# A change to a kernel

A Trainium2 kernel in raw Bass. Each change is traced through the code before it is run; then its result is given, and at the end why.

## The inputs

From the reference program:

~~~python
D_MODEL = 2048
BATCH = 1
SEQ = 256
DEPTH = 1
EPS = 1e-6
SSD_WIDTH = D_MODEL // 2
SSD_HEAD_DIM = 64
SSD_HEADS = SSD_WIDTH // SSD_HEAD_DIM
SSD_GROUPS = 2
SSD_STATE = 128
SSD_CONV = 4
SSD_CHUNK = 128
ATT_WIDTH = D_MODEL - SSD_WIDTH
ATT_HEAD_DIM = 128
ATT_HEADS = ATT_WIDTH // ATT_HEAD_DIM
ATT_KV_HEADS = 4
IDX_HEADS = 16
IDX_HEAD_DIM = 64
IDX_TOPK_MAX = 256
Q_BLOCK = 128
D_FF = 4 * D_MODEL
MIX_WIDTH = SSD_WIDTH + ATT_WIDTH
DT_COL_SCALE = 0.1
N_Z = SSD_WIDTH
N_BC = SSD_GROUPS * SSD_STATE
CONV_CH = SSD_WIDTH + 2 * N_BC
N_DT = SSD_HEADS
N_Q = ATT_HEADS * ATT_HEAD_DIM
N_KV = ATT_KV_HEADS * ATT_HEAD_DIM
N_QI = IDX_HEADS * IDX_HEAD_DIM
N_KI = IDX_HEAD_DIM
N_WI = IDX_HEADS
IN_SIZES = (N_Z, CONV_CH, N_DT, N_Q, N_KV, N_KV, N_QI, N_KI, N_WI)
IN_WIDTH = N_Z + CONV_CH + N_DT + N_Q + 2 * N_KV + N_QI + N_KI + N_WI
N_MIXERS = 4
FOX_HEADS = 16
FOX_HEAD_DIM = D_MODEL // FOX_HEADS
LRU_WIDTH = 2688
LRU_BLOCKS = 16
CONV_WIDTH = 4
LRU_C = 8.0
def setup_inputs(seed=0):
    out = dict(first_inputs(seed))
    for name, value in second_inputs(seed + 1).items():
        if name != "x":
            out[name + "_2"] = value
    return out
def setup_inputs(seed=0):
    import zlib
    import numpy as np
    out = dict(_drawn_inputs(seed))
    spreads = {}
    factors = {'conv_b': 6.945,
     'g_ssd': 12.521,
     'g_q': 8.0,
     'g_k': 8.0,
     'g_kidx': 4.6,
     'g_mlp': 3.274,
     'fox_b_f_2': 24.48,
     'norm_g_2': 8.0}
    for name, (base, spread) in spreads.items():
        noise = np.random.default_rng([zlib.crc32(name.encode()), seed]).standard_normal(out[name].shape)
        drawn = base * np.exp(spread * noise) if base else spread * noise
        out[name] = __import__('jax').numpy.asarray(drawn.astype(out[name].dtype))
    for name, factor in factors.items():
        out[name] = (out[name] * factor).astype(out[name].dtype)
    return out
~~~

## The kernel

This version passes the check below. Parts that the changes do not touch are left out, as marked.

~~~python
from contextlib import ExitStack
import concourse.bass as bass
from concourse import mybir
P = 128
TOK = 256
NT = TOK // P
D = 2048
KT = D // P
EPS = 1e-6
NEG = -1e30
SSD_W, HEADS_S, HD_S, GROUPS, STATE, TAPS = 1024, 16, 64, 2, 128, 4
HPG = HEADS_S // GROUPS
CONV_CH = SSD_W + 2 * GROUPS * STATE
HEADS_A, KV_A, HD = 8, 4, 128
HEADS_I, HD_I = 16, 64
# ... lines 16 to 21 left out
C_V = C_K + KV_A * HD
C_QI = C_V + KV_A * HD
# ... lines 24 to 27 left out
HEADS_F = 16
F = 4 * D
HALF = F // 2
UP = HALF // 512
DOWN = D // 512
HT = HALF // P
# ... lines 34 to 36 left out
ALU = mybir.AluOpType
# ... lines 38 to 43 stand in the diff
    ctx = ExitStack()
    with ctx:
        def sem(name):
            return ctx.enter_context(nc.semaphore(name))
        def sb(name, shape, dt=F32):
            return ctx.enter_context(nc.sbuf_tensor(name, shape, dt))
        X = sb("X", [P, NT, D])
# ... lines 51 to 60 stand in the diff
            end = start
            for layer in layers:
                at = start
                for name, shape, dt in layer:
                    T[name] = nc.alloc_sbuf_tensor_at(name, shape, dt, offset=at)
                    size = 2 if dt == BF16 else 4
                    for n in shape[1:]:
                        size *= n
                    at += -(-size // 32) * 32
                end = max(end, at)
            assert end <= nc.sbuf_usable_end
            return end
        T = {}
# ... lines 74 to 80 stand in the diff
                            ("BM", [P, NT, GROUPS * STATE], F32), ("Y", [P, NT, SSD_W], F32),
# ... lines 82 to 88 stand in the diff
                    [("ST", [P, GROUPS, 512], F32)])
        at = region(at, [("U", [P, CONV_CH // P, TAPS - 1 + TOK], F32)],
                    [("Q", [P, NT, HEADS_A * HD], F32), ("K", [P, NT, KV_A * HD], F32)],
                    [("Z", [P, NT, SSD_W], F32)])
        at = region(at, [("QI", [P, HEADS_I // 2, TOK], F32), ("R", [P, 2, 512], F32)],
                    [("QT", [P, HEADS_A, TOK], F32), ("KTt", [P, KV_A, TOK], F32)])
        at = region(at, [("KI2", [P, NT, 2 * HD_I], F32), ("KIT", [P, TOK], F32), ("SC", [P, 3 * P], F32),
                         ("WK", [P, TOK], F32), ("GT", [P, TOK], F32), ("EQ", [P, TOK], F32),
# ... lines 97 to 104 stand in the diff
        region(at, [("FV", [P, NT, D], F32), ("PTf", [P, HEADS_F, 3 * P], F32), ("Lf", [P, 2, 3 * P], F32),
                    ("FS", [P, 10, NT * HEADS_F], F32), ("FB", [P, HEADS_F], F32),
                    ("NCB", [P, NT, HEADS_F], BF16), ("NC", [P, NT, 3 * HEADS_F], F32),
                    ("NCT", [3 * HEADS_F, TOK], BF16), ("OH", [3 * HEADS_F, HEADS_F], BF16),
# ... lines 109 to 120 stand in the diff
        bank = [ctx.enter_context(nc.psum_tensor(f"bank{i}", [P, 512], F32)) for i in range(8)]
        acc = [[bank[0], bank[1]], [bank[2], bank[3]]]
        side = bank[4:8]
        raw_landed = [sem(f"raw_landed{i}") for i in range(4)]
        hi_ready = sem("hi_ready")
        lo_ready = sem("lo_ready")
        chunk_used = sem("chunk_used")
# ... lines 128 to 134 stand in the diff
        narrow_low = sem("narrow_low")
        g1_landed = sem("g1_landed")
        vec_landed = sem("vec_landed")
        gs_landed = sem("gs_landed")
        fb_landed = sem("fb_landed")
        consts_ready = sem("consts_ready")
        pool_order = sem("pool_order")
        dve_order = sem("dve_order")
        act_order = sem("act_order")
        sum_ready = sem("sum_ready")
# ... lines 145 to 151 stand in the diff
        hl_ready = sem("hl_ready")
        out_stored = sem("out_stored")
        x_final = sem("x_final")
        step = {n: sem(n) for n in (
            "ki_var", "ki_std", "ki_rows", "scores_used",
            "qk_var", "qk_std", "qk_normed", "logits_ready", "exp_ready", "probs_ready",
# ... lines 158 to 165 stand in the diff
               ("k", C_K), ("q", C_Q), ("q", C_Q + 512),
# ... lines 167 to 173 left out
        B_WOUT, O_WOUT = B_WIN + len(WIN), O_WIN + len(WIN)
        B_M1, O_M1 = B_WOUT + DOWN, O_WOUT + DOWN
        B_HALF, O_HALF = UP + 2 * DOWN, UP + DOWN
        B_FOX, O_FOX = B_M1 + 2 * B_HALF, O_M1 + 2 * O_HALF
        B_FOUT, O_FOUT = B_FOX + len(FOX), O_FOX + len(FOX)
        B_M2, O_M2 = B_FOUT + DOWN, O_FOUT + DOWN
# ... lines 180 to 182 left out
        def use(name):
            uses[name] = (len(uses) % 4, len(uses) // 4)
# ... lines 185 to 210 left out
        for h in range(HEADS_F):
            FOX_AT[FOX_S + 2 * h].append(("S", 1, h))
# ... lines 213 to 218 stand in the diff
            for u in MIX_AT[n]:
                use(u)
# ... lines 221 to 226 left out
        for n in range(8):
            use(("xt", 3, n))
        def score_heads(g):
# ... lines 230 to 236 stand in the diff
        def wait_full(eng, name):
            b, n = uses[name]
            eng.wait_ge(side_full[b], n + 1)
        def wait_emptied(eng, name):
            b, n = uses[name]
            eng.wait_ge(side_free[b], n + 1)
        def wait_free(eng, name):
            b, n = uses[name]
            if n:
                eng.wait_ge(side_free[b], n)
        def full(ins, name):
            ins.then_inc(side_full[uses[name][0]], 1)
        def free(ins, name):
            ins.then_inc(side_free[uses[name][0]], 1)
# ... lines 251 to 257 left out
        def _(sp):
            def chunk(w, b, j, k0, col):
                if not (isinstance(b, int) and b == 0):
                    sp.wait_ge(chunk_used, 4 * b + j - 3)
                src = w[k0 * P:(k0 + 4) * P, col].rearrange("(k p) n -> p k n", p=P)
                sp.dma_start(raw[:, j, :, :], src).then_inc(raw_landed[j], 16)
            def panel(w, b, k0, col):
                for j in range(4):
                    chunk(w, b, j, k0 + 4 * j, slice(col, col + 512))
# ... lines 267 to 281 stand in the diff
                                chunk(w_a, b + 2 * i + s, j, 4 * j,
                                      bass.ds(half * HALF + 512 * (2 * i + s), 512))
                    panel(w_a, b + UP - 1, 0, half * HALF + 512 * (UP - 1))
# ... lines 285 to 327 stand in the diff
                pool.memset(t[:, :], 0.0).then_inc(pool_order, 1)
            def causal_select(t):
                for c in (0, 2 * P):
                    last = pool.affine_select(out=t[:, c:c + P], in_=t[:, c:c + P], compare_op=ALU.is_ge,
                                              fill=NEG, base=0, pattern=[[-1, P]], channel_multiplier=1)
                return last
            pool.memset(ident[:, :], 0.0).then_inc(pool_order, 1)
            causal(FMm)
            pool.memset(U[:, :, 0:TAPS - 1], 0.0).then_inc(pool_order, 1)
# ... lines 337 to 346 left out
            pool.dma_start(PR[0:48, :], conv_w[0].rearrange("j (i p) -> (j i) p", p=P)).then_inc(vec_landed, 16)
# ... lines 348 to 353 stand in the diff
            pool.dma_start(GS[:, :], g_ssd[0].unsqueeze(0).broadcast_to([P, SSD_W])).then_inc(gs_landed, 16)
# ... lines 355 to 371 left out
        def _(act):
            order = [0]
            def after(ins):
                order[0] += 1
                ins.then_inc(act_order, 1)
                act.wait_ge(act_order, order[0])
            def hi(b, j):
                act.wait_ge(raw_landed[j], landed(b, j))
                act.activation(wh[:, j, :, :], raw[:, j, :, :], ACT.Copy).then_inc(hi_ready, 1)
# ... lines 381 to 383 left out
            def take_quarter(m, q):
# ... lines 385 to 393 stand in the diff
                hi(b, 0)
# ... lines 395 to 444 left out
            def mlp(b0, o0, u0, which):
                def relu(u, o_par, k, b):
                    if k == 0:
                        act.wait_ge(chunk_used, 4 * b + 4)
                    act.wait_ge(hl_ready, 2 * u + k + 1)
                    act.activation(RB[:, k, :], acc[o_par][k][:, :], ACT.Relu)\
                       .then_inc(acc_freed[o_par][k], 1)
                def high(u, k, tile):
                    act.wait_ge(sq_ready, 2 * u + k + 1)
                    act.activation(hh[:, tile, :], RB[:, k, :].rearrange("p (f t) -> p f t", f=2), ACT.Copy)\
                       .then_inc(hh_ready, 1)
                def hidden(j, u, o_par, b, tile0):
                    if j < 2:
                        relu(u, o_par, j, b)
                    if j in (1, 2):
                        k = j - 1
                        at = tile0 + 2 * k
                        high(u, k, slice(at, at + 2) if isinstance(at, int) else bass.ds(at, 2))
                for half in range(2):
                    b, o, u = b0 + half * B_HALF, o0 + half * O_HALF, u0 + half * UP
                    for j in range(2 if half else 3, 4):
                        hi(b, j)
                    with act.Fori(0, UP // 2 - 1) as i:
                        for s in (1, 2):
                            for j in range(4):
                                hi(b + 2 * i + s, j)
                                hidden(j, u + 2 * i + s - 1, (o + s - 1) % 2, b + 2 * i + s - 1,
                                       4 * (2 * i + s - 1))
                    for j in range(4):
                        hi(b + UP - 1, j)
                        hidden(j, u + UP - 2, (o + UP - 2) % 2, b + UP - 2, 4 * (UP - 2))
                    for n in range(DOWN):
                        for j in range(8):
                            hi(b + UP + 2 * n + j // 4, j % 4)
                            if n == 0 and j < 3:
                                hidden(j, u + UP - 1, (o + UP - 1) % 2, b + UP - 1, 4 * (UP - 1))
                            if which == 4 and half == 0 and n == 0 and 3 <= j < 7:
                                squares(3, j - 3)
                            if half == 1 and n > 0 and j == 3:
                                squares(which, n - 1)
                            if half == 1 and n > 0 and j == 5 and which == 1:
                                take_quarter(2, n - 1)
                    last = b + UP + 2 * DOWN
# ... lines 488 to 502 stand in the diff
                    if t < NT - 1 or q < 3:
# ... lines 504 to 506 left out
            def dt_logs(T, asked, told):
                act.wait_ge(asked, 1)
                act.activation(T[:, 2, :], T[:, 1, :], ACT.Exp).then_inc(told, 1)
                act.wait_ge(asked, 2)
                act.activation(T[:, 4, :], T[:, 3, :], ACT.Ln).then_inc(told, 1)
# ... lines 512 to 553 left out
            def mix_side(n):
# ... lines 555 to 563 left out
                if n == 10:
                    wait_full(act, ("rbc", 0))
# ... lines 566 to 572 stand in the diff
                    act.activation(DTS[:, 8, 0:16], VB[:, 16:32], ACT.Exp).then_inc(step["dt_b"], 1)
# ... lines 574 to 738 left out
        def _(dve):
            order = [0]
            def after(ins):
                order[0] += 1
# ... lines 743 to 749 stand in the diff
                dve.wait_ge(xh_ready, sem_n)
                bk = side_bank(name)[:, :]
                dst = slice(2 * n, 2 * n + 2)
                ins = dve.tensor_tensor(XL[:, dst, :].rearrange("p k t -> p (k t)"), bk,
                                        XH[:, dst, :].bitcast(F32).rearrange("p k t -> p (k t)"), ALU.subtract)
                free(ins, name)
# ... lines 756 to 762 left out
            def inverse_root(m, n):
# ... lines 764 to 777 stand in the diff
                    low_quarter(m, 2)
# ... lines 779 to 786 stand in the diff
# ... lines 787 to 789 left out
            def log1p_exp(T, ready, done, n0):
                dve.wait_ge(done, n0 + 1)
                dve.tensor_scalar(T[:, 3, :], T[:, 2, :], 1.0, None, ALU.add).then_inc(ready, 1)
# ... lines 793 to 802 left out
            def add_panel(o, b, q, dst, scale=None, first=False):
                dve.wait_ge(chunk_used, 4 * b + 4)
                cols = slice(512 * q, 512 * q + 512)
                for t in range(NT):
# ... lines 807 to 809 left out
                    elif scale is not None:
                        ins = dve.scalar_tensor_tensor(out=dst[:, t, cols], in0=src, scalar=scale[:, t:t + 1],
# ... lines 812 to 870 left out
            def mlp(b0, o0, u0, dst, m):
# ... lines 872 to 886 left out
                for half in range(2):
# ... lines 888 to 890 left out
                    with dve.Fori(0, UP // 2 - 1) as i:
                        for s in (1, 2):
                            for j in range(4):
                                lo(b + 2 * i + s, j)
                                hidden(j, u + 2 * i + s - 1, (o + s - 1) % 2, i + (o + s - 1) // 2 + 1,
# ... lines 896 to 903 stand in the diff
                            lo(b + UP + 2 * n + j // 4, j % 4)
# ... lines 905 to 907 left out
                            if n > 0 and j == 1:
                                add_panel(o + UP + n - 1, b + UP + 2 * n - 1, n - 1, dst, scale,
# ... lines 910 to 921 stand in the diff
# ... lines 922 to 927 left out
            def summed(o):
                for t in range(NT):
                    dve.wait_ge(acc_freed[o % 2][t], o // 2 + 1)
                dve.engine_nop().then_inc(sum_ready, 1)
# ... lines 932 to 936 left out
            def narrow_rows(m):
# ... lines 938 to 943 left out
                free(ins, ("narrow_rows", m))
# ... lines 945 to 951 stand in the diff
                dve.tensor_scalar(SQS[:, 0:2], SQS[:, 0:2], 1.0 / HD_I, EPS, ALU.mult, ALU.add)\
# ... lines 953 to 1183 left out
                dve.tensor_tensor(T[:, 7, :], T[:, 6, :], T[:, 5, :], ALU.subtract).then_inc(step["lf_ready"], 1)
# ... lines 1185 to 1194 left out
                dve.tensor_tensor(p2, p2, p1, ALU.subtract).then_inc(step["nc_ready"], 1)
# ... lines 1196 to 1204 left out
            def fox_side(n):
# ... lines 1206 to 1217 left out
                if n >= 18 and n % 2 == 0:
                    attn_probs(1, (n - 18) // 2, Lf, FST)
# ... lines 1220 to 1239 stand in the diff
                for j in range(4):
# ... lines 1241 to 1259 left out
            for n in range(DOWN):
                for j in range(4):
# ... lines 1262 to 1265 left out
                            attn_low(h)
# ... lines 1267 to 1275 stand in the diff
            for k in range(2):
                dve.memset(RB[:, k, :], 0.0).then_inc(hl_ready, 1)
# ... lines 1278 to 1291 left out
            def fox_panel(q):
                cols, o = slice(512 * q, 512 * q + 512), O_FOUT + q
# ... lines 1294 to 1317 stand in the diff
                                                   op0=ALU.mult, op1=ALU.add)
# ... lines 1319 to 1325 stand in the diff
                ins.then_inc(step["hb_gained"], 1)
# ... lines 1327 to 1331 left out
            for n in range(DOWN):
                for j in range(4):
                    if n or j >= 2:
                        lo(B_FOUT + n, j)
                    if n == 0 and j >= 2:
# ... lines 1337 to 1366 stand in the diff
            mlp(B_M2, O_M2, 2 * UP, HB, 3)
# ... lines 1368 to 1372 left out
            dve.wait_ge(step["hb_gained"], 4)
            for q in range(4):
                cols = slice(512 * q, 512 * q + 512)
                for t in range(NT):
                    ins = dve.scalar_tensor_tensor(out=X[:, t, cols], in0=HB[:, t, cols], scalar=rstd[:, 5, t:t + 1],
# ... lines 1378 to 1380 left out
        def _(pe):
            def acc_wait(o, n=None):
                n = o // 2 if n is None else n
                if not (isinstance(n, int) and n == 0):
# ... lines 1385 to 1391 stand in the diff
                        sh, sl = (z[:, k0 + kk, t * P:(t + 1) * P] for z in (h, l))
                        mh, ml = wh[:, j, kk, :], wl[:, j, kk, :]
                        pe.matmul(o, sh, mh, start=first and kk == 0, stop=False)
                        pe.matmul(o, sh, ml, start=False, stop=False)
# ... lines 1396 to 1403 stand in the diff
                        mh, ml = XH[:, k0 + kk, :], XL[:, k0 + kk, :]
                        pe.matmul(o, sh, mh, start=first and kk == 0 and f % 2 == 0, stop=False,
                                  skip_group_check=True)
                        pe.matmul(o, sh, ml, start=False, stop=False, skip_group_check=True)
# ... lines 1408 to 1421 stand in the diff
                if not late:
                    turn_quarter(m, 0)
                    turn_quarter(m, 1)
# ... lines 1425 to 1432 stand in the diff
                    if not late and j < 2:
# ... lines 1434 to 1443 left out
            def mlp(m, b0, o0, u0):
                for half in range(2):
                    b, o, u = b0 + half * B_HALF, o0 + half * O_HALF, u0 + half * UP
                    if half == 0:
                        first_panel(cols, m, b, o)
                    else:
                        panel(cols, b, o)
                    with pe.Fori(0, UP // 2 - 1) as i:
                        for s in (1, 2):
                            for k in range(2):
                                pe.wait_ge(acc_freed[(o + s) % 2][k], i + (o + s) // 2)
                            for j in range(4):
                                cols(b + 2 * i + s, j, (o + s) % 2, j == 0, j == 3, 4 * j)
                    panel(cols, b + UP - 1, o + UP - 1)
                    for n in range(DOWN):
                        on = o + UP + n
                        acc_wait(on)
                        for j in range(8):
                            if n == 0:
                                pe.wait_ge(hl_ready, 2 * (u + j) + 4)
                            rows(b + UP + 2 * n + j // 4, j % 4, on % 2, j == 0, j == 7, 4 * j, hh, hl)
                            if half == 1 and m == 1 and n > 0 and j == 3:
                                turn_quarter(2, n - 1)
# ... lines 1467 to 1503 left out
            def turn4(name, blocks):
                for i, blk in enumerate(blocks):
                    mm = pe.transpose(side_bank(name)[:, i * P:(i + 1) * P], blk, ident[:, :])
                return mm
            def fill(name):
# ... lines 1509 to 1515 stand in the diff
                    o = bk[0:h.shape[2], 0:TOK]
                    for k in range(KT):
                        pe.matmul(o, h[:, k, :], XH[:, k, :], start=k == 0, stop=False)
                        pe.matmul(o, h[:, k, :], XL[:, k, :], start=False, stop=False)
                        mm = pe.matmul(o, l[:, k, :], XH[:, k, :], start=False, stop=k == KT - 1)
                elif kind == "narrow_rows":
                    m = name[1]
                    src = FTT if m else SMT
                    wait_emptied(pe, ("narrow", m))
                    w = src.shape[0]
                    for t in range(NT):
                        mm = pe.transpose(bk[:, t * w:(t + 1) * w], src[:, t * P:(t + 1) * P], ident[0:w, 0:w])
                elif kind == "rbc":
                    pe.wait_ge(step["rs_ready"], 1 if name[1] == 0 else 2)
                    for t in range(NT):
# ... lines 1531 to 1538 stand in the diff
                elif kind == "score":
                    if name[1] == 0:
                        wait_emptied(pe, "ki")
                    mm = index_scores(name[1])
# ... lines 1543 to 1615 left out
                else:
                    pe.wait_ge(step["nc_ready"], 1)
                    for t in range(NT):
                        mm = pe.transpose(bk[0:3 * HEADS_F, t * P:(t + 1) * P], NC[:, t, :], ident[:, :])
                full(mm, name)
            def side_work(plan, n):
# ... lines 1622 to 1627 stand in the diff
                    panel(cols if kind in TFORM else rows, B_WIN + n, O_WIN + n, MIX_AT, 4 * n)
# ... lines 1629 to 1676 left out
~~~

## The check

Each version is built for the chip and then run in the instruction-level simulator with its race detector on. The run must end, and the outputs must be finite and agree with the reference within bounds. A version can fail by a data race, a semaphore race, a deadlock, NaN or inf, wrong values, a read of memory that it has not written, or a refusal by the build. The simulator fills memory that was never written with NaN and refuses most reads of bytes that still belong to an earlier tile. The race detector takes semaphore waits and drains, with what follows from them, as order. Queue order serves between TensorE's matmuls and transposes, except in the row-tile case below; on another engine it does not order a compute instruction's write after an earlier compute instruction's read, whatever the distance. It also counts as data races, when nothing orders them, two engines on one PSUM bank and 32-partition quadrant, reads included; two matmuls from different row tiles of one tiling mode into one bank and quadrant; and two Pool instructions in which different Q7 cores both read or both write the same 16 partitions, the cores being counted from each operand's start partition. A wait on an engine's compute instruction covers its earlier compute instructions. Most reads of SBUF or PSUM bytes last written under another tensor's name are refused, padding included.

## Change 1, to the kernel above

~~~diff
--- before.py
+++ after.py
@@ -38,6 +38,7 @@
 ACT = mybir.ActivationFunctionType
 AX = mybir.AxisListType.X
 SCALE = HD ** -0.5
+PARAMS = TAPS * 12 + 14
 def hybrid_then_fox(nc, x, g_mix, w_in, conv_w, conv_b, dt_bias, a_log, d_skip, g_ssd, g_q, g_k,
                     g_kidx, w_out, g_mlp, w_up, w_down, norm_g, mlp_w1, mlp_w2, fox_w_in, fox_b_f,
                     fox_w_out, out):
@@ -51,10 +52,11 @@
         XH = sb("XH", [P, KT, TOK], F32R)
         XL = sb("XL", [P, KT, TOK], F32R)
         wh = sb("wh", [P, 4, 4, 512], F32R)
-        G = sb("G", [P, D])
         ident = sb("ident", [P, P])
         junk = sb("junk", [P, 512], BF16)
         ssq = sb("ssq", [P, NT, 4])
+        GR = sb("GR", [KT, P])
+        gT = sb("gT", [P, 4 * KT])
         rstd = sb("rstd", [P, 6, NT])
         arena = -(-nc.sbuf_base // 32) * 32
         def region(start, *layers):
@@ -74,7 +76,7 @@
         arena = region(arena, [("raw", [P, 4, 4, 512], F32)], [("wl", [P, 4, 4, 512], F32R)])
         raw, wl = T["raw"], T["wl"]
         at = region(arena, [("SM", [P, NT, W_SMALL], F32), ("VB", [P, 3 * HEADS_S + HD_I], F32),
-                            ("PR", [TAPS * 12 + 14, P], F32), ("PC", [P, TAPS * 12 + 14], F32),
+                            ("PR", [PARAMS + 3 * KT, P], F32), ("PC", [P, PARAMS], F32),
                             ("SQS", [P, 96], F32), ("DTS", [P, 10, NT * HEADS_S], F32),
                             ("FMm", [P, 3 * P], F32), ("Um", [P, P], F32), ("Vm", [P, P], F32),
                             ("MK", [P, 3 * P], F32), ("CB", [P, NT * GROUPS, P], F32),
@@ -82,7 +84,6 @@
                             ("XD", [P, NT, SSD_W], F32)])
         at2 = region(at, [("E", [P, HEADS_S, P], F32)], [("GS", [P, SSD_W], F32)])
         at3 = region(at2, [("XC", [P, CONV_CH // P, TOK], F32)], [("PTm", [P, HEADS_A, 3 * P], F32)])
-        region(at, [("XN0", [P, NT, D], F32)])
         low = region(at, [("NHm", [P, KT, W_SMALL], F32R)])
         region(low, [("NRm", [P, KT, W_SMALL], F32)], [("NLm", [P, KT, W_SMALL], F32R)])
         at = region(at3, [("RCm", [P, TOK], F32), ("SMT", [W_SMALL, TOK], F32)], [("XDD", [P, SSD_W], F32)],
@@ -97,8 +98,8 @@
                          ("CS", [P, TOK], F32), ("M8", [P, 8], F32)],
                     [("Lm", [P, 4, 3 * P], F32), ("V", [P, NT, KV_A * HD], F32)])
         at = region(arena, [("HB", [P, NT, D], F32)], [("FQ", [P, HEADS_F, TOK], F32)])
-        region(at, [("hh", [P, HT, TOK], F32R), ("hl", [P, HT, TOK], F32R), ("RB", [P, 2, 512], F32)])
-        region(at, [("G1", [P, D], F32), ("HG", [P, NT, D], F32), ("XG", [P, NT, D], F32)])
+        region(at, [("hh", [P, HT, TOK], F32R), ("hl", [P, HT, TOK], F32R), ("RB", [P, 2, 512], F32), ("G", [P, D], F32)])
+        region(at, [("G1", [P, D], F32)])
         at = region(at, [("FK", [P, HEADS_F, TOK], F32)])
         low = region(at, [("NHf", [P, KT, HEADS_F], F32R)])
         region(low, [("NRf", [P, KT, HEADS_F], F32)], [("NLf", [P, KT, HEADS_F], F32R)])
@@ -109,12 +110,12 @@
                     ("FMf", [P, 3 * P], F32), ("Uf", [P, P], F32), ("ONE", [P, P], F32),
                     ("FST", [P, 16], F32), ("RCf", [P, TOK], F32), ("FTT", [HEADS_F, TOK], F32)])
         SM, VB, PR, PC, SQS, DTS, FMm, Um, Vm, MK = (T[n] for n in "SM VB PR PC SQS DTS FMm Um Vm MK".split())
-        CB, BM, Y, XD, E, GS, XC, PTm, XN0, XDD, ST = (T[n] for n in "CB BM Y XD E GS XC PTm XN0 XDD ST".split())
+        CB, BM, Y, XD, E, GS, XC, PTm, XDD, ST = (T[n] for n in "CB BM Y XD E GS XC PTm XDD ST".split())
         U, Q, K, Z, QI, R, QT, KTt, KI2, KIT = (T[n] for n in "U Q K Z QI R QT KTt KI2 KIT".split())
         SC, WK, GT, EQ, CS, M8, Lm, V = (T[n] for n in "SC WK GT EQ CS M8 Lm V".split())
-        HB, FQ, hh, hl, RB, HG, XG, FK, G1, FV, PTf = (T[n] for n in "HB FQ hh hl RB HG XG FK G1 FV PTf".split())
+        HB, FQ, hh, hl, RB, FK, G1, FV, PTf = (T[n] for n in "HB FQ hh hl RB FK G1 FV PTf".split())
         Lf, FS, FB, NCB, NC, NCT, OH, FMf, Uf, ONE = (T[n] for n in "Lf FS FB NCB NC NCT OH FMf Uf ONE".split())
-        FST = T["FST"]
+        FST, G = T["FST"], T["G"]
         narrow = {0: (T["NHm"], T["NRm"], T["NLm"]), 2: (T["NHf"], T["NRf"], T["NLf"])}
         SMT, FTT = T["SMT"], T["FTT"]
         RCm, RCf = T["RCm"], T["RCf"]
@@ -128,7 +129,7 @@
         acc_freed = [[sem(f"acc_freed{p}{b}") for b in range(2)] for p in range(2)]
         side_full = [sem(f"side_full{i}") for i in range(4)]
         side_free = [sem(f"side_free{i}") for i in range(4)]
-        x_landed = [sem(f"x_landed{i}") for i in range(4)]
+        x_landed = [sem(f"x_landed{i}") for i in range(5)]
         g_landed = sem("g_landed")
         narrow_landed = sem("narrow_landed")
         narrow_high = sem("narrow_high")
@@ -145,7 +146,11 @@
         ssq_ready = sem("ssq_ready")
         var_ready = sem("var_ready")
         std_ready = sem("std_ready")
-        xn_ready = sem("xn_ready")
+        gmix_landed = sem("gmix_landed")
+        gains_ready = sem("gains_ready")
+        piece_landed = [sem(f"piece_landed{k}") for k in range(KT)]
+        piece_high = sem("piece_high")
+        piece_low = sem("piece_low")
         xh_ready = sem("xh_ready")
         sq_ready = sem("sq_ready")
         hh_ready = sem("hh_ready")
@@ -158,8 +163,7 @@
             "oh_ready", "conv_start", "conv_done", "silu_done",
             "dt_a", "dt_b", "adt_ready", "decay_in", "m_ready",
             "st_ready", "z_gated", "y_ready", "yss_ready", "y_var", "y_std",
-            "yn_ready", "skip_ready", "fl_ready", "f_a", "f_b", "lf_ready", "nc_ready", "rs_ready", "hg_ready",
-            "hb_gained")}
+            "yn_ready", "skip_ready", "fl_ready", "f_a", "f_b", "lf_ready", "nc_ready", "rs_ready", "hb_gained")}
         block = ctx.enter_context(nc.Block())
         WIN = [("qi", C_QI), ("qi", C_QI + 512),
                ("xbc", C_XBC), ("xbc", C_XBC + 512), ("xbc", C_XBC + 1024),
@@ -213,6 +217,7 @@
             FOX_AT[FOX_PT + 2 * h].append(("PT", 1, h))
         for h in range(HEADS_F):
             FOX_AT[FOX_O.get(h, 48 if h < 14 else 49)].append(("O", 1, h))
+        use("gmix")
         for n in range(8):
             use(("xt", 0, n))
         for n in sorted(MIX_AT):
@@ -230,7 +235,7 @@
             t, per, n = (0, 4, g) if g < 4 else (1, 2, g - 4)
             return t, per, [n % 2 + 2 * (per * (n // 2) + i) for i in range(per)]
         def ahead(part, b, n):
-            if n > 2:
+            if n > (3 if b == 0 else 2):
                 part(b + n // 4, n % 4)
         def side_bank(name):
             return side[uses[name][0]]
@@ -267,15 +272,12 @@
             def narrow_weights(w, dst, col, width, n0):
                 sp.dma_start(dst[:, :, n0:n0 + width], w[:, col:col + width].rearrange("(k p) n -> p k n", p=P))\
                   .then_inc(narrow_landed, 16)
-            def gain(src, used):
-                sp.wait_ge(xn_ready, 4 * used)
-                sp.dma_start(G[:, :], src.unsqueeze(0).broadcast_to([P, D])).then_inc(g_landed, 16)
-            def mlp(w_a, w_b, b0, next_gain, used):
+            def mlp(w_a, w_b, b0, last_gain=None):
                 for half in range(2):
                     b = b0 + half * B_HALF
                     panel(w_a, b, 0, half * HALF)
-                    if half == 0:
-                        gain(next_gain, used)
+                    if half == 0 and last_gain is not None:
+                        sp.dma_start(G[:, :], last_gain.unsqueeze(0).broadcast_to([P, D])).then_inc(g_landed, 16)
                     with sp.Fori(0, UP // 2 - 1) as i:
                         for s in (1, 2):
                             for j in range(4):
@@ -285,43 +287,51 @@
                     for n in range(DOWN):
                         for m in range(2):
                             panel(w_b, b + UP + 2 * n + m, half * HT + 16 * m, 512 * n)
+            def x_part(i, c0, width):
+                cols = slice(c0, c0 + width)
+                sp.dma_start(X[:, :, cols], x[0].rearrange("(t p) n -> p t n", p=P)[:, :, cols])\
+                  .then_inc(x_landed[i], 16)
             for q in range(4):
-                cols = slice(512 * q, 512 * q + 512)
-                sp.dma_start(X[:, :, cols], x[0].rearrange("(t p) n -> p t n", p=P)[:, :, cols])\
-                   .then_inc(x_landed[q], 16)
-                sp.dma_start(G[:, cols], g_mix[0:1, cols].broadcast_to([P, 512])).then_inc(x_landed[q], 16)
-                if q < 3:
-                    chunk(w_in[0], 0, q, 4 * q, slice(C_QI, C_QI + 512))
-            chunk(w_in[0], 0, 3, 12, slice(C_QI, C_QI + 512))
+                if q == 0:
+                    x_part(0, 0, 256)
+                    x_part(4, 256, 256)
+                else:
+                    x_part(q, 512 * q, 512)
+                for kk in range(4):
+                    k = 4 * q + kk
+                    sp.dma_start(raw[:, q, kk, :], w_in[0][k * P:(k + 1) * P, C_QI:C_QI + 512])\
+                      .then_inc(piece_landed[k], 16)
             for n in range(1, len(WIN)):
                 for j in range(4):
                     chunk(w_in[0], B_WIN + n, j, 4 * j, slice(WIN[n][1], WIN[n][1] + 512))
                     if n == 1 and j == 1:
-                        wait_full(sp, ("xt", 0, 7))
                         narrow_weights(w_in[0], narrow[0][1], C_KI, W_KW, 0)
                         narrow_weights(w_in[0], narrow[0][1], C_DT, HEADS_S, W_KW)
-                if n == 1:
-                    gain(g_mlp[0], 1)
             for n in range(DOWN):
                 panel(w_out[0], B_WOUT + n, 0, 512 * n)
-            mlp(w_up[0], w_down[0], B_M1, norm_g[0, 0], 2)
+            mlp(w_up[0], w_down[0], B_M1)
             for n, (kind, col) in enumerate(FOX):
                 panel(fox_w_in[0], B_FOX + n, 0, col)
                 if n == 0:
                     narrow_weights(fox_w_in[0], narrow[2][1], 3 * D, HEADS_F, 0)
-                    gain(norm_g[0, 2], 3)
             for n in range(DOWN):
                 panel(fox_w_out[0], B_FOUT + n, 0, 512 * n)
                 if n == 0:
                     sp.dma_start(G1[:, :], norm_g[0, 1].unsqueeze(0).broadcast_to([P, D])).then_inc(g1_landed, 16)
-            mlp(mlp_w1[0], mlp_w2[0], B_M2, norm_g[0, 3], 4)
+            mlp(mlp_w1[0], mlp_w2[0], B_M2, norm_g[0, 3])
             for q in range(4):
                 sp.wait_ge(x_final, q + 1)
                 sp.dma_start(out[0].rearrange("(t p) n -> p t n", p=P)[:, :, 512 * q:512 * q + 512],
                              X[:, :, 512 * q:512 * q + 512]).then_inc(out_stored, 16)
             sp.wait_ge(out_stored, 64)
         def landed(b, j):
-            return 16 * (b + 1)
+            return 16 * b
+        def split(b, j):
+            return 4 * b + j - 3
+        def x_arrived(eng, q, part=1):
+            eng.wait_ge(x_landed[q], 16)
+            if q == 0 and part == 1:
+                eng.wait_ge(x_landed[4], 16)
         @block.gpsimd
         def _(pool):
             def causal(t):
@@ -348,6 +358,9 @@
             pool.dma_start(PR[48:60, :], conv_b[0].rearrange("(i p) -> i p", p=P)).then_inc(vec_landed, 16)
             pool.dma_start(PR[60:61, :], g_q[0:1]).then_inc(vec_landed, 16)
             pool.dma_start(PR[61:62, :], g_k[0:1]).then_inc(vec_landed, 16)
+            for i, v in enumerate((g_mlp[0], norm_g[0, 0], norm_g[0, 2])):
+                pool.dma_start(PR[PARAMS + KT * i:PARAMS + KT * (i + 1), :], v.rearrange("(k p) -> k p", p=P))\
+                    .then_inc(vec_landed, 16)
             for c, n, v in ((0, 16, dt_bias), (16, 16, a_log), (32, 16, d_skip), (48, 64, g_kidx)):
                 pool.dma_start(VB[:, c:c + n], v[0].unsqueeze(0).broadcast_to([P, n])).then_inc(vec_landed, 16)
             wait_full(pool, ("diag", 1, 1))
@@ -385,9 +398,14 @@
                 if m == 1:
                     act.wait_ge(chunk_used, 4 * (B_WOUT + DOWN - 1) + q + 1)
                 for n in (2 * q, 2 * q + 1):
-                    wait_full(act, ("xt", m, n))
-                    act.activation(XH[:, 2 * n:2 * n + 2, :].rearrange("p k t -> p (k t)"),
-                                   side_bank(("xt", m, n))[:, :], ACT.Copy).then_inc(xh_ready, 1)
+                    take_pair(m, n)
+            def take_pair(m, n):
+                wait_full(act, ("xt", m, n))
+                for i in range(2):
+                    k = 2 * n + i
+                    ins = act.activation(XH[:, k, :], side_bank(("xt", m, n))[:, i * TOK:(i + 1) * TOK], ACT.Copy,
+                                         scale=gT[:, m * KT + k:m * KT + k + 1])
+                ins.then_inc(xh_ready, 1)
             def root(m, n):
                 std(var_ready, n, std_ready, rstd[:, m, :], rstd[:, m, :])
             def late_norm(m, b):
@@ -488,15 +506,19 @@
                     if half == 0:
                         hi(last, 0)
                         hi(last, 1)
-            take_quarter(0, 0)
-            hi(0, 0)
-            take_quarter(0, 1)
-            hi(0, 1)
-            take_quarter(0, 2)
-            hi(0, 2)
-            take_quarter(0, 3)
+            def piece(k):
+                act.wait_ge(piece_landed[k], 16)
+                act.activation(wh[:, k // 4, k % 4, :], raw[:, k // 4, k % 4, :], ACT.Copy).then_inc(piece_high, 1)
+            act.dma_start(GR[:, :], g_mix[0].rearrange("(k p) -> k p", p=P)).then_inc(gmix_landed, 16)
+            wait_full(act, "gmix")
+            free(act.activation(gT[:, 0:KT], side_bank("gmix")[:, 0:KT], ACT.Copy), "gmix")
+            wait_emptied(act, "gmix")
+            for n in range(8):
+                take_pair(0, n)
+                piece(2 * n)
+                piece(2 * n + 1)
             def first_squares(q):
-                act.wait_ge(x_landed[q], 32)
+                x_arrived(act, q)
                 for t in range(NT):
                     ins = act.activation(junk[:, :], X[:, t, 512 * q:512 * q + 512], ACT.Square,
                                          accum_out=ssq[:, t, q:q + 1])
@@ -566,7 +588,10 @@
                     free(act.activation(RCm[:, :], side_bank(("rbc", 0))[:, 0:TOK], ACT.Copy), ("rbc", 0))
                 if n == 6:
                     wait_full(act, "params")
-                    free(act.activation(PC[:, :], side_bank("params")[:, 0:62], ACT.Copy), "params")
+                    act.activation(gT[:, KT:], side_bank("params")[:, PARAMS:PARAMS + 3 * KT], ACT.Copy)\
+                        .then_inc(gains_ready, 1)
+                    act.wait_ge(gains_ready, 1)
+                    free(act.activation(PC[:, :], side_bank("params")[:, 0:PARAMS], ACT.Copy), "params")
                 if n == 9:
                     std(step["ki_var"], 1, step["ki_std"], SQS[:, 2:4], SQS[:, 0:2])
                 if n == 10:
@@ -743,7 +768,7 @@
                 ins.then_inc(dve_order, 1)
                 dve.wait_ge(dve_order, order[0])
             def lo(b, j):
-                dve.wait_ge(hi_ready, 4 * b + j + 1)
+                dve.wait_ge(hi_ready, split(b, j))
                 dve.tensor_tensor(wl[:, j, :, :], raw[:, j, :, :], wh[:, j, :, :].bitcast(F32), ALU.subtract)\
                    .then_inc(lo_ready, 1)
             def low_xt(name, n, sem_n):
@@ -764,14 +789,22 @@
                 dve.wait_ge(std_ready, n)
                 dve.reciprocal(rstd[:, m, :], rstd[:, m, :]).then_inc(step["rs_ready"], 1)
                 dve.wait_ge(step["rs_ready"], n)
-            def gained(m, q):
-                cols = slice(512 * q, 512 * q + 512)
-                for t in range(NT):
-                    ins = dve.tensor_tensor((HB if m else XN0)[:, t, cols], X[:, t, cols], G[:, cols], ALU.mult)
-                ins.then_inc(xn_ready, 1)
+            def low_pair(m, n):
+                dve.wait_ge(xh_ready, (0, 12, 20, 36)[m] + n + 1)
+                if m:
+                    dve.wait_ge(gains_ready, 1)
+                else:
+                    wait_emptied(dve, "gmix")
+                for i in range(2):
+                    k = 2 * n + i
+                    ins = dve.scalar_tensor_tensor(out=XL[:, k, :],
+                                                   in0=side_bank(("xt", m, n))[:, i * TOK:(i + 1) * TOK],
+                                                   scalar=gT[:, m * KT + k:m * KT + k + 1],
+                                                   in1=XH[:, k, :].bitcast(F32), op0=ALU.mult, op1=ALU.subtract)
+                free(ins, ("xt", m, n))
             def low_quarter(m, q):
                 for n in (2 * q, 2 * q + 1):
-                    low_xt(("xt", m, n), n, (0, 12, 20, 36)[m] + n + 1)
+                    low_pair(m, n)
             def late_norm(m, b, o):
                 lo(b, 0)
                 if m == 1:
@@ -779,8 +812,6 @@
                 add_panel(o, b - 1, 3, X, rstd[:, 1, :] if m == 2 else None)
                 summed(o)
                 lo(b, 1)
-                dve.wait_ge(g_landed, 16 * m)
-                gained(m, 3)
                 lo(b, 2)
                 low_quarter(m, 3)
                 if m == 1:
@@ -896,8 +927,6 @@
                                        4 * (2 * i + s - 1))
                     for j in range(4):
                         lo(b + UP - 1, j)
-                        if m == 3 and half == 0:
-                            fox_added(j)
                         hidden(j, u + UP - 2, (o + UP - 2) % 2, (o + UP - 2) // 2 + 1, 4 * (UP - 2))
                     for n in range(DOWN):
                         for j in range(8):
@@ -910,12 +939,8 @@
                                           m == 3 and half == 0)
                                 if half == 1:
                                     summed(o + UP + n - 1)
-                            if half == 1 and n > 0 and m == 1:
-                                if j == 2:
-                                    dve.wait_ge(g_landed, 16 * 2)
-                                    gained(2, n - 1)
-                                if j == 5:
-                                    low_quarter(2, n - 1)
+                            if half == 1 and n > 0 and m == 1 and j == 5:
+                                low_quarter(2, n - 1)
                             if half == 1 and n > 0 and m == 3 and j == 5:
                                 last_gain(n - 1)
                             if half == 0 and n == 0 and m == 3 and j == 7:
@@ -945,7 +970,7 @@
                 wait_emptied(dve, ("narrow_rows", m))
             def index_keys():
                 narrow_rows(0)
-                dve.wait_ge(vec_landed, 16 * 8)
+                dve.wait_ge(vec_landed, 16 * 11)
                 for t in range(NT):
                     after(dve.tensor_tensor_reduce(KI2[:, t, 0:HD_I], SM[:, t, 0:HD_I], SM[:, t, 0:HD_I], 1.0, 0.0,
                                                    ALU.mult, ALU.add, SQS[:, t:t + 1]))
@@ -1220,20 +1245,14 @@
                 if n == 47:
                     fox_low(0)
                     fox_low(1)
-            def first_quarter(q):
-                dve.wait_ge(x_landed[q], 32)
-                gained(0, q)
-            first_quarter(0)
-            low_quarter(0, 0)
-            lo(0, 0)
-            first_quarter(1)
-            low_quarter(0, 1)
-            first_quarter(2)
-            lo(0, 1)
-            first_quarter(3)
-            low_quarter(0, 2)
-            lo(0, 2)
-            low_quarter(0, 3)
+            def piece(k):
+                dve.wait_ge(piece_high, k + 1)
+                dve.tensor_tensor(wl[:, k // 4, k % 4, :], raw[:, k // 4, k % 4, :],
+                                  wh[:, k // 4, k % 4, :].bitcast(F32), ALU.subtract).then_inc(piece_low, 1)
+            for n in range(8):
+                low_pair(0, n)
+                piece(2 * n)
+                piece(2 * n + 1)
             seen = {}
             prev = None
             for n, (kind, col) in enumerate(WIN):
@@ -1267,9 +1286,6 @@
                     if n and j == 1:
                         add_panel(O_WOUT + n - 1, B_WOUT + n - 1, n - 1, X)
                         summed(O_WOUT + n - 1)
-                    if n and j == 2:
-                        dve.wait_ge(g_landed, 16)
-                        gained(1, n - 1)
                     if n == DOWN - 1 and j >= 2:
                         low_quarter(1, j - 2)
             late_norm(1, B_M1, O_WOUT + 3)
@@ -1294,24 +1310,13 @@
                 dve.wait_ge(ssq_ready, 10 + q)
                 if q == 0:
                     dve.wait_ge(g1_landed, 16)
-                    dve.wait_ge(g_landed, 16 * 3)
                 for t in range(NT):
                     dve.tensor_tensor(HB[:, t, cols], acc[o % 2][t][:, :], G1[:, cols], ALU.mult)\
                        .then_inc(acc_freed[o % 2][t], 1)
-            def both_gains(q):
+            def fox_added(q):
                 cols, o = slice(512 * q, 512 * q + 512), O_FOUT + q
                 for t in range(NT):
                     dve.wait_ge(acc_freed[o % 2][t], o // 2 + 1)
-                    ins = dve.tensor_tensor(HG[:, t, cols], HB[:, t, cols], G[:, cols], ALU.mult)
-                ins.then_inc(step["hg_ready"], 1)
-                dve.wait_ge(step["hg_ready"], q + 1)
-            def residual_gained(q):
-                cols = slice(512 * q, 512 * q + 512)
-                for t in range(NT):
-                    ins = dve.tensor_tensor(XG[:, t, cols], X[:, t, cols], G[:, cols], ALU.mult)
-                after(ins)
-            def fox_added(q):
-                cols = slice(512 * q, 512 * q + 512)
                 for t in range(NT):
                     ins = dve.scalar_tensor_tensor(out=X[:, t, cols], in0=HB[:, t, cols],
                                                    scalar=rstd[:, 4, t:t + 1], in1=X[:, t, cols],
@@ -1319,7 +1324,7 @@
                 ins.then_inc(sum_ready, 1)
             def last_gain(q):
                 dve.wait_ge(ssq_ready, 18 + q)
-                dve.wait_ge(g_landed, 16 * 4)
+                dve.wait_ge(g_landed, 16)
                 cols = slice(512 * q, 512 * q + 512)
                 for t in range(NT):
                     ins = dve.tensor_tensor(HB[:, t, cols], HB[:, t, cols], G[:, cols], ALU.mult)
@@ -1337,30 +1342,17 @@
                         fox_low(j + 4)
                     if n and j == 1:
                         fox_panel(n - 1)
-                        both_gains(n - 1)
-                    if n and j == 2:
-                        residual_gained(n - 1)
-                    if n == 3 and j == 3:
-                        residual_gained(3)
             lo(B_M2, 0)
             mean_square(4, 13).then_inc(var_ready, 1)
             fox_panel(3)
             inverse_root(4, 3)
-            def both(q):
-                cols = slice(512 * q, 512 * q + 512)
-                for t in range(NT):
-                    ins = dve.scalar_tensor_tensor(out=HG[:, t, cols], in0=HG[:, t, cols],
-                                                   scalar=rstd[:, 4, t:t + 1], in1=XG[:, t, cols],
-                                                   op0=ALU.mult, op1=ALU.add)
-                ins.then_inc(xn_ready, 1)
-            both(0)
-            both(1)
+            fox_added(0)
+            fox_added(1)
             low_quarter(3, 0)
             lo(B_M2, 1)
             low_quarter(3, 1)
-            both(2)
-            both_gains(3)
-            both(3)
+            fox_added(2)
+            fox_added(3)
             low_quarter(3, 2)
             lo(B_M2, 2)
             low_quarter(3, 3)
@@ -1385,7 +1377,7 @@
                     for t in range(2):
                         pe.wait_ge(acc_freed[o % 2][t], n)
             def rows(b, j, o_par, first, last, k0, h=XH, l=XL):
-                pe.wait_ge(lo_ready, 4 * b + j + 1)
+                pe.wait_ge(lo_ready, split(b, j))
                 for kk in range(4):
                     for t in range(NT):
                         o = acc[o_par][t][:, :]
@@ -1396,8 +1388,14 @@
                         mm = pe.matmul(o, sl, mh, start=False, stop=last and kk == 3)
                 mm.then_inc(chunk_used, 1)
             def cols(b, j, o_par, first, last, k0):
-                pe.wait_ge(lo_ready, 4 * b + j + 1)
+                opening = isinstance(b, int) and b == 0
+                if not opening:
+                    pe.wait_ge(lo_ready, split(b, j))
                 for kk in range(4):
+                    if opening:
+                        if kk % 2 == 0:
+                            wait_emptied(pe, ("xt", 0, 2 * j + kk // 2))
+                        pe.wait_ge(piece_low, 4 * j + kk + 1)
                     for f in range(4):
                         o = acc[o_par][f // 2][:, TOK * (f % 2):TOK * (f % 2 + 1)]
                         sh, sl = (z[:, j, kk, f * P:(f + 1) * P] for z in (wh, wl))
@@ -1408,14 +1406,16 @@
                         mm = pe.matmul(o, sl, mh, start=False, stop=last and kk == 3, skip_group_check=True)
                 mm.then_inc(chunk_used, 1)
             def turn_quarter(m, q):
-                pe.wait_ge(xn_ready, 4 * m + q + 1)
-                src = (XN0, HB, HB, HG)[m]
+                if m:
+                    pe.wait_ge(sum_ready, 4 * (m - 1) + q + 1)
                 for n in (2 * q, 2 * q + 1):
+                    if m == 0:
+                        x_arrived(pe, q, n % 2)
                     wait_free(pe, ("xt", m, n))
                     bk = side_bank(("xt", m, n))
                     for i in range(4):
                         k, t = 2 * n + i // 2, i % 2
-                        mm = pe.transpose(bk[:, i * P:(i + 1) * P], src[:, t, k * P:(k + 1) * P], ident[:, :])
+                        mm = pe.transpose(bk[:, i * P:(i + 1) * P], X[:, t, k * P:(k + 1) * P], ident[:, :])
                     full(mm, ("xt", m, n))
             def first_panel(form, m, b, o, plan={}):
                 late = m in (1, 2)
@@ -1425,8 +1425,9 @@
                 for j in range(4):
                     if j == 0:
                         acc_wait(o)
-                    wait_emptied(pe, ("xt", m, 2 * j))
-                    wait_emptied(pe, ("xt", m, 2 * j + 1))
+                    if m:
+                        wait_emptied(pe, ("xt", m, 2 * j))
+                        wait_emptied(pe, ("xt", m, 2 * j + 1))
                     form(b, j, o % 2, j == 0, j == 3, 4 * j)
                     if late and j == 1:
                         turn_quarter(m, 3)
@@ -1509,7 +1510,10 @@
                 wait_free(pe, name)
                 bk = side_bank(name)
                 kind = name if isinstance(name, str) else name[0]
-                if kind == "narrow":
+                if kind == "gmix":
+                    pe.wait_ge(gmix_landed, 16)
+                    mm = pe.transpose(bk[:, 0:KT], GR[:, :], ident[0:KT, 0:KT])
+                elif kind == "narrow":
                     m = name[1]
                     pe.wait_ge(narrow_low, m // 2 + 1)
                     h, _, l = narrow[m]
@@ -1531,8 +1535,9 @@
                         mm = pe.matmul(bk[:, t * P:(t + 1) * P], rstd[:, name[1], t:t + 1].broadcast_to([P, P]),
                                        ident[:, :], start=True, stop=True)
                 elif kind == "params":
-                    pe.wait_ge(vec_landed, 16 * 8)
-                    mm = pe.transpose(bk[:, 0:62], PR[:, :], ident[0:62, 0:62])
+                    pe.wait_ge(vec_landed, 16 * 11)
+                    n = PARAMS + 3 * KT
+                    mm = pe.transpose(bk[:, 0:n], PR[:, :], ident[0:n, 0:n])
                 elif kind == "ki":
                     pe.wait_ge(step["ki_rows"], 4)
                     mm = turn4(name, [KI2[:, t, :] for t in range(NT)])
@@ -1622,6 +1627,7 @@
                 for name in plan.get(n, ()):
                     fill(name)
             pe.wait_ge(consts_ready, 1)
+            fill("gmix")
             first_panel(cols, 0, B_WIN, O_WIN, MIX_AT)
             for n, (kind, col) in enumerate(WIN):
                 if n:
~~~

### Trace

1. Hunks in order:
   - `PARAMS` = 62.
   - `G` leaves the fixed area; `GR` [16,128] and `gT` [128,64] join it.
   - `PR` grows to 110 rows. `XN0`, `HG`, `XG` go; `G` follows `RB`.
   - `x_landed` has 5; `gmix_landed`, `gains_ready`, 16 `piece_landed`, `piece_high`, `piece_low` are new; `xn_ready`, `hg_ready` go.
   - `use("gmix")` is first; `ahead` skips item 3 for block 0.
   - SP: X in five parts, block 0 as 16 pieces, most gain loads gone. `landed` and `split` renumber.
   - Pool: three gain loads. ACT: scaled `take_pair`, `piece`, gain copy. DVE: `low_pair`, `piece`, earlier `fox_added`. PE: `opening`, transposes of `X`, fill of `gmix`.

2. Do the chunk counts still agree? Block 0 no longer increments `raw_landed`, `hi_ready` or `lo_ready`. For b=1, j=0, `landed` gives 16, the first increment of `raw_landed[0]`, and `split` gives 4+0-3=1, the first `hi_ready`. For b=2, j=3 they give 32 and 8. Chunk (0,3) formerly came through `ahead` with n=3; `n > (3 if b == 0 else 2)` drops it and begins at n=4, which is (1,0). The callers of `ahead` are left out. `chunk_used` still rises once per `cols` call, so the SP wait 4b+j-3 is unchanged.

3. The opening panel. Piece k fills `raw[:, k//4, k%4]` from rows kP at `C_QI`, which is `WIN[0]`. ACT waits for `piece_landed[k]` at 16; DVE waits for `piece_high` k+1 and writes `wl` over the same raw bytes; PE waits for `piece_low` 4j+kk+1. At j=0, kk=0 it needs pair 0 and piece 0; at j=1, kk=2, pair 3 and piece 6; at j=3, kk=3, pair 7 and piece 15. The pair index 2j+kk//2 equals k//2, so both XH and XL are ready. The overlay is read as `raw` before `wl` replaces it, piece by piece.

4. Can the side banks lock? `gmix` takes index 0, bank 0. Pairs 0 to 7 take banks 1,2,3,0,1,2,3,0. PE fills `gmix`, then quarters 0 and 1; pair 3 waits for `side_free[0]` 1, supplied by ACT's copy into `gT`. ACT takes pair 0, pieces 0 and 1, pair 1, pieces 2 and 3; DVE follows in the same order. Quarter 2 reuses banks 1 and 2 after pairs 0 and 1 are freed. Nothing in the ring waits backwards. The other uses all move by one index, so each still waits for the use four places before it.

5. Is any PSUM bank read by ACT and DVE at once? `take_pair` increments `xh_ready` on its second activation; `low_pair` waits for that count before reading the bank and frees it on its own last instruction. ACT is by then on another bank. The bases 0, 12, 20, 36 stand because each pair still makes one increment.

6. Operands. `scalar_tensor_tensor` has one PSUM tensor, an SBUF tensor and a [P,1] SBUF scalar. The Trainium skill limits a VectorE instruction to one PSUM tensor input, which holds. ACT's `scale` is a [P,1] pointer, an allowed form. The value (x·g) − XH is the former low part.

7. Who writes `gT` before its first read? Columns 0:16 come from ACT, which then executes `wait_emptied(act, "gmix")`; DVE has the same wait. Columns 16:64 come from the params bank columns 62:110, then `act.wait_ge(gains_ready, 1)`; DVE waits in `low_pair` for m≥1. Indices m·16+k pick g_mlp, norm_g[0,0], norm_g[0,2] for m=1,2,3, matching the former loads.

8. Is `vec_landed` complete? Four PR loads, three gain loads and four VB loads make 11. Both printed waits became 16·11. Uses in omitted lines are not visible. The transpose takes 110 rows with a 110×110 identity and gives 110 columns, inside one bank.

9. X arrival. Pair 0 reads columns 0:256 and waits `x_landed[0]`; pair 1 reads 256:512 and waits 0 and 4. Later quarters wait 16, the single DMA on that semaphore. `first_squares` uses part=1 and so waits both.

10. `sum_ready` replaces `xn_ready`. W_OUT gives 1 to 4, the first MLP's half 1 gives 5 to 8 (three in the loop, one in `late_norm`), `fox_added` gives 9 to 12. `turn_quarter` waits for 4(m-1)+q+1: 1–4, 5–8, 9–12. In `late_norm`, `summed(o)` precedes `lo(b, 1)`, and PE reaches quarter 3 only after chunk j=1, so it does not block. For m=3, quarters 0 and 1 are added first; DVE issues `lo(B_M2, 1)`, low_quarter 1, `fox_added(2)` and `fox_added(3)` before low_quarter 2, so PE can go on to quarters 2 and 3.

11. Could PE still be reading X when DVE writes it? The transposes of m=1 precede matmuls whose `chunk_used` the later `add_panel` waits for. Those of m=2 precede all FOUT matmuls. Closed by `dve.wait_ge(chunk_used, 4 * b + 4)` and the FOUT counterpart through `ssq_ready`.

12. `fox_added` reads HB that DVE wrote in `fox_panel`. It waits `acc_freed[o % 2][t]` at o//2+1, carried by exactly those writes, and follows `inverse_root(4, 3)`. Does the second MLP's first write of HB race with that read on the same engine? `fox_added` increments `sum_ready`, PE waits for it, its matmuls lead to `chunk_used`, and `add_panel` waits for that. The read is therefore ordered.

13. Removed waits. The G reuse waits on `xn_ready` go with the reuse: G is loaded once, and `last_gain` waits for 16. G's address, relative to the end of HB: hh 32768, hl 32768, RB 4096, so it starts at 69632. FOX tensors: FK 16384, FV to 32768, PTf to 57344, Lf to 60416, FS to 61696, FTT ends at 67424. No overlap. Mixer tensors there are dead; SP has passed `chunk_used` ≥ 4·B_M2 by then.

14. `narrow_weights` loses its wait for pair 7, which protected XN0 in the same bytes. XN0 is gone. NRm overlaps E, GS and XC, and the printed GS load waits for a later `diag`. Initial writers in omitted lines cannot be checked. Space falls: 8192 bytes leave the fixed area, 768 enter.

15. Weighing: no printed line leaves a read unordered or a count unmet. The riskiest access is `fox_added` reading HB and writing X early, closed by `acc_freed` and the `sum_ready` to `chunk_used` chain. What remains is omitted uses of the renumbered semaphores. The forecast is a pass.

Verdict before the run: it passes the check (chance of passing: 83 in 100).

### Result

The version passed the check. It also gave the right result on a Trainium2 chip.

## Why change 1 passed

A near version failed with a semaphore race:

~~~text
SemaphoreRace: PE (I-5185) waits for semaphore $119 x_landed0 >= 16, which can be met by SP (I-123) (incremented it to 16) and also by SP (I-124) (incremented it to 32): on hardware the wait may pass after either.
~~~

From that version to this one:

~~~diff
--- before.py
+++ after.py
@@ -130,5 +130,5 @@
         side_full = [sem(f"side_full{i}") for i in range(4)]
         side_free = [sem(f"side_free{i}") for i in range(4)]
-        x_landed = [sem(f"x_landed{i}") for i in range(4)]
+        x_landed = [sem(f"x_landed{i}") for i in range(5)]
         g_landed = sem("g_landed")
         narrow_landed = sem("narrow_landed")
@@ -149,4 +149,5 @@
         gmix_landed = sem("gmix_landed")
         gains_ready = sem("gains_ready")
+        piece_landed = [sem(f"piece_landed{k}") for k in range(KT)]
         piece_high = sem("piece_high")
         piece_low = sem("piece_low")
@@ -287,12 +288,12 @@
                         for m in range(2):
                             panel(w_b, b + UP + 2 * n + m, half * HT + 16 * m, 512 * n)
-            def x_part(q, c0, width):
+            def x_part(i, c0, width):
                 cols = slice(c0, c0 + width)
                 sp.dma_start(X[:, :, cols], x[0].rearrange("(t p) n -> p t n", p=P)[:, :, cols])\
-                  .then_inc(x_landed[q], 16)
+                  .then_inc(x_landed[i], 16)
             for q in range(4):
                 if q == 0:
                     x_part(0, 0, 256)
-                    x_part(0, 256, 256)
+                    x_part(4, 256, 256)
                 else:
                     x_part(q, 512 * q, 512)
@@ -300,5 +301,5 @@
                     k = 4 * q + kk
                     sp.dma_start(raw[:, q, kk, :], w_in[0][k * P:(k + 1) * P, C_QI:C_QI + 512])\
-                      .then_inc(raw_landed[q], 16)
+                      .then_inc(piece_landed[k], 16)
             for n in range(1, len(WIN)):
                 for j in range(4):
@@ -325,9 +326,11 @@
             sp.wait_ge(out_stored, 64)
         def landed(b, j):
-            return 16 * (b + 4)
+            return 16 * b
         def split(b, j):
             return 4 * b + j - 3
         def x_arrived(eng, q, part=1):
-            eng.wait_ge(x_landed[q], 16 * (part + 1) if q == 0 else 16)
+            eng.wait_ge(x_landed[q], 16)
+            if q == 0 and part == 1:
+                eng.wait_ge(x_landed[4], 16)
         @block.gpsimd
         def _(pool):
@@ -505,5 +508,5 @@
                         hi(last, 1)
             def piece(k):
-                act.wait_ge(raw_landed[k // 4], 16 * (k % 4 + 1))
+                act.wait_ge(piece_landed[k], 16)
                 act.activation(wh[:, k // 4, k % 4, :], raw[:, k // 4, k % 4, :], ACT.Copy).then_inc(piece_high, 1)
             act.dma_start(GR[:, :], g_mix[0].rearrange("(k p) -> k p", p=P)).then_inc(gmix_landed, 16)
~~~

The change splits the first load of X and of the opening weights into many small DMAs whose partial arrival is waited for. The place most easily broken is the semaphore under those DMAs. In the near version `x_part(0, 0, 256)` and `x_part(0, 256, 256)` both add 16 to `x_landed[0]`, and PE waits for 16 before the first pair. The message names it: PE (I-5185) waits for x_landed0 >= 16, which SP (I-123) or SP (I-124) can meet. The Trainium skill's DMA page gives the rule: engines finish independently, so two DMAs in flight on one semaphore can fill each other's count, and the first half may not have landed.

Here the second part goes to `x_part(4, 256, 256)`, and `x_arrived` waits `eng.wait_ge(x_landed[q], 16)`, adding `eng.wait_ge(x_landed[4], 16)` for part 1 of quarter 0. Each wait is for the full count of one DMA.

The near version's pieces had the same form: four DMAs on `raw_landed[q]` with waits at 16·(k%4+1). That semaphore race is likely too; the message does not name it, and no run shows it alone. `.then_inc(piece_landed[k], 16)` closes it, and `landed` becomes `16 * b` because block 0 no longer counts on `raw_landed`.

The trace in hindsight. The forecast was right. Step 9 decided it, with "the single DMA on that semaphore"; step 3 noted `piece_landed[k]` at 16 but did not ask why each piece has its own semaphore. The last step named `fox_added` as the riskiest access, not the DMA counts.

Step 14 is false in one name of "NRm overlaps E, GS and XC". `GS` starts where `E` starts and takes 4096 bytes. `NHm` starts there too and takes 64 bytes for each of its `W_SMALL` columns, of which there are at least 80 (64 for the key and 16 for dt), so `NRm` begins past the end of `GS`. It is `NHm` that overlaps `GS`.

Steps 2, 8, 11 and 14 leaned on omitted lines; the pass settles those doubts for the simulator's checks.

To carry over. When one DMA is split so that consumers can start on a part, check that each part awaited by itself has its own semaphore, or that the other parts' increments which its wait does not count are ordered after that wait or after the increments it counts; otherwise a partial count on a shared one can be filled by the other DMA's engines.
